# A change to a kernel

A Trainium2 kernel in raw Bass. Each change is traced through the code before it is run; then its result is given, and at the end why.

## The inputs

From the reference program:

~~~python
D_MODEL = 1024
BATCH = 1
SEQ = 1024
DEPTH = 1
DEC_BATCH = 8
DEC_SEQ = 1
PAST_LEN = 256
PAGE_SIZE = 128
N_HEADS = 8
HEAD_DIM = 64
ATT_WIDTH = N_HEADS * HEAD_DIM
IDX_HEADS = 4
IDX_DIM = 64
TOPK_MAX = 256
Q_BLOCK = 128
N_BUCKETS = 32
MAX_DISTANCE = 128
SSM_WIDTH = 512
GROUP = 16
N_GROUPS = SSM_WIDTH // GROUP
STATE_DIM = 64
DT_MIN = 0.001
DT_MAX = 0.1
D_FF = 4 * D_MODEL
CONV_W = 3
EPS = 1e-6
SPLITS = (ATT_WIDTH, ATT_WIDTH, ATT_WIDTH, IDX_HEADS * IDX_DIM, IDX_DIM, IDX_HEADS, SSM_WIDTH, D_MODEL, D_MODEL)
IN_WIDTH = sum(SPLITS)
kernel_name = "dsa_s5_gated_hybrid_step"
~~~

The reference program's inputs, by name, type and shape:

~~~text
x_prompt: float32 [1, 1024, 1024]
x_sample: float32 [8, 1, 1024]
cache_k: float32 [1, 20, 128, 8, 64]
cache_v: float32 [1, 20, 128, 8, 64]
cache_kidx: float32 [1, 20, 128, 64]
state_ssm_re: float32 [1, 8, 32, 64]
state_ssm_im: float32 [1, 8, 32, 64]
state_conv: float32 [1, 8, 2, 8192]
page_table: int32 [8, 2]
rel_bias: float32 [32, 8]
w_in: float32 [1, 1024, 4420]
g_pre_mix: float32 [1, 1024]
g_post_mix: float32 [1, 1024]
lam_re: float32 [1, 32, 64]
lam_im: float32 [1, 32, 64]
log_dt: float32 [1, 32]
b_re: float32 [1, 32, 64, 16]
b_im: float32 [1, 32, 64, 16]
c_re: float32 [1, 32, 16, 64]
c_im: float32 [1, 32, 16, 64]
d_skip: float32 [1, 512]
w_glu: float32 [1, 512, 512]
b_glu: float32 [1, 512]
w_att_out: float32 [1, 512, 1024]
w_ssm_out: float32 [1, 512, 1024]
w_o: float32 [1, 1024, 1024]
g_pre_ffn: float32 [1, 1024]
g_post_ffn: float32 [1, 1024]
w_up: float32 [1, 1024, 8192]
conv_w: float32 [1, 3, 8192]
conv_b: float32 [1, 8192]
w_down: float32 [1, 4096, 1024]
~~~

## The kernel

This version passes the check below. Parts that the changes do not touch are left out, as marked.

~~~python
# ... lines 1 to 4 stand in the diff
from concourse import mybir
ALU = mybir.AluOpType
ACT = mybir.ActivationFunctionType
AX = mybir.AxisListType
F32 = mybir.dt.float32
F32R = mybir.dt.float32r
I32 = mybir.dt.int32
P = 128
D = 1024
KD = D // P
NP = 1024
NS = 8
T = NP + NS
NT = NP // P
TILES = [(i * P, P) for i in range(NT)] + [(NP, NS)]
CH = T // 3
BANK = 512
H, HD = 8, 64
AW = H * HD
# ... lines 24 to 26 left out
SK = PAST + 1
STOPK = SK // 4
NB = 32
SW, GC, NG, ST = 512, 16, 32, 64
L = 8
NC = NP // L
# ... lines 33 to 35 left out
LATE_ROUNDS = 12
TAKEN = -3.4e38
HIDE = -1.0e30
Q0, K0, V0, QI0, KI0, U0, GA0, GS0 = 0, 512, 1024, 1536, 1792, 1860, 2372, 3396
def split3(pe, out, wh, wl, xh, xl, first, last):
    pe.matmul(out, wh, xh, start=first, stop=False)
# ... lines 42 to 50 stand in the diff
def thirds(ps, slot, m=P):
    return ps[0:m, 3 * slot:3 * slot + 3, 0:CH]
def as_thirds(ap):
    return ap.rearrange("p (c t) -> p c t", c=3)
def newton_rstd(dve, rstd, std, var, done, base=0):
    dve.reciprocal(rstd[:, :], std[:, :]).then_inc(done, 1)
# ... lines 57 to 65 left out
def phase_norm(nc, g):
    with ExitStack() as ctx:
        sb = lambda n, s, d=F32: ctx.enter_context(nc.sbuf_tensor(n, s, d))
# ... lines 69 to 77 left out
        sem = g.sem
# ... lines 79 to 83 left out
        xn_done, turned, hi_done, lo_done = (sem("n_" + s) for s in ("xn_done", "turned", "hi_done", "lo_done"))
        block = ctx.enter_context(nc.Block())
        @block.sync
        def _(sp):
            xv = g.x_prompt.rearrange("b (i p) d -> p (b i) d", p=P)
            sp.dma_start(gain[:, :], g.g_pre_mix.partition_broadcast(P)).then_inc(gain_in, 16)
            sp.dma_start(g.ident[:, :], g.c_ident).then_inc(ident_in, 16)
            for q, (a, b) in enumerate(groups):
# ... lines 92 to 95 left out
        def _(act):
# ... lines 97 to 113 left out
            for i, (t0, n) in enumerate(TILES):
# ... lines 115 to 119 left out
                act.wait_ge(turned, i + 1)
                act.activation(g.hT_h[:, :, t0:t0 + n],
                               psf[:, (i % 2) * 1024:(i % 2) * 1024 + 1024].rearrange(
                                   "p (k t) -> p k t", k=KD)[:, :, 0:n], ACT.Copy).then_inc(hi_done, 1)
        @block.vector
        def _(dve):
# ... lines 126 to 133 left out
            def low_part(i):
                t0, n = TILES[i]
                dve.wait_ge(hi_done, i + 1)
                dve.tensor_tensor(g.hT_l[:, :, t0:t0 + n],
                                  psf[:, (i % 2) * 1024:(i % 2) * 1024 + 1024].rearrange(
                                      "p (k t) -> p k t", k=KD)[:, :, 0:n],
                                  g.hT_h[:, :, t0:t0 + n].bitcast(F32), ALU.subtract).then_inc(lo_done, 1)
            for i, (_, n) in enumerate(TILES):
                for q, (a, _) in enumerate(groups):
                    if i == a:
                        norms(q)
                if i >= 2:
                    dve.wait_ge(turned, i - 1)
# ... lines 147 to 152 left out
        def _(pe):
            pe.wait_ge(ident_in, 16)
            for i, (_, n) in enumerate(TILES):
# ... lines 156 to 158 left out
                for k in range(KD):
                    o = (i % 2) * 1024 + k * P
                    mm = pe.transpose(psf[:, o:o + n], xn[0:n, i % 2, k * P:(k + 1) * P], g.ident[0:n, 0:n])
                mm.then_inc(turned, 1)
def phase_project(nc, g):
    with ExitStack() as ctx:
        sb = lambda n, s, d=F32: ctx.enter_context(nc.sbuf_tensor(n, s, d))
        ps, sem = g.ps, g.sem
        wst = sb("j_wst", [P, 2, KD, P])
        wh = sb("j_wh", [P, 2, KD, P], F32R)
        wl = sb("j_wl", [P, 2, KD, P], F32R)
# ... lines 170 to 192 left out
        s_done, rel_done, acc_done, dve_step = (sem("j_" + s) for s in ("s_done", "rel_done", "acc_done", "dve_step"))
# ... lines 194 to 202 left out
        def scores_of(u):
            return [s for s in range(4 * (u - SU), 4 * (u - SU) + 4) if 0 <= s < len(scores)]
# ... lines 205 to 207 left out
        def _(sp):
# ... lines 209 to 232 left out
            def tok_store(n):
# ... lines 234 to 236 left out
                if kind == "u":
                    dst = g.d_u.rearrange("(k l) c -> k l c", l=L)[:, :, m * P:(m + 1) * P]
                else:
                    dst = outs[kind][0].rearrange("(i p) c -> p i c", p=P)[:, :, m * P:(m + 1) * P]
                sp.dma_start(dst, tok[:, n % 2, :, :]).then_inc(tok_out[n % 2], 16)
                if m == 3:
                    q = n // 4
                    sp.wait_ge(sam_copied, q + 1)
                    dst = g.d_us if kind == "u" else outs[kind][1]
                    sp.dma_start(dst, tok_s[:, q, :]).then_inc(sam_out, 16)
# ... lines 247 to 267 left out
        def _(pool):
# ... lines 269 to 277 left out
            for n in range(len(tail)):
# ... lines 279 to 286 left out
                pool.tensor_copy(kvs[:, n // 4, n % 4, :], ring[:, u % 2, NP:T]).then_inc(kvs_done, 1)
        @block.scalar
        def _(act):
            def high(u, s, n, half):
                act.wait_ge(w_in[s], half)
                if not isinstance(u, int) or u >= 2:
                    act.wait_ge(unit_done, u - 1)
                act.activation(wh[:, s, :, 0:n], wst[:, s, :, 0:n], ACT.Copy).then_inc(w_hi, 1)
            def relu(s):
                i, _ = scores[s]
                n = (i + 1) * P
                act.wait_ge(s_done, s + 1)
# ... lines 299 to 307 left out
            for u in range(NLEAD):
                col, n, kind = units[u]
                for s in scores_of(u)[0:2]:
# ... lines 311 to 313 left out
                for s in scores_of(u)[2:]:
# ... lines 315 to 321 left out
                dst = {"qi": lambda: g.qiT[:, u, :], "kw": lambda: g.kwT[:, :], "q": lambda: g.qT[:, u - 3, :]}[kind]()
                if kind == "kw":
                    act.activation(as_thirds(g.kiT2[ID:P, :]), thirds(ps, u % 2, ID), ACT.Copy)
                act.activation(as_thirds(dst), thirds(ps, u % 2, n), ACT.Copy).then_inc(evac, 1)
# ... lines 326 to 365 left out
        def _(dve):
# ... lines 367 to 372 left out
            def top_rounds(n, last):
                while n > 0 and at[0] <= last:
# ... lines 375 to 390 left out
            for s, (i, h) in enumerate(scores):
# ... lines 392 to 404 left out
                top_rounds(2, i if h == JH - 1 else i - 1)
            top_rounds(10 ** 6, NT - 1)
        @block.tensor
        def _(pe):
            def unit(u, s, n):
# ... lines 410 to 422 stand in the diff
                if s >= 1:
                    pe.wait_ge(rel_done, s)
                else:
                    pe.wait_ge(kw_copied, 2)
                r = (h % 2) * ID
                keys = g.kwT if h % 2 == 0 else g.kiT2
                for c in range(0, (i + 1) * P, BANK):
                    n = min(BANK, (i + 1) * P - c)
                    mm = pe.matmul(psf[:, 6 * BANK + c:6 * BANK + c + n], g.qiT[r:r + ID, h // 2, i * P:(i + 1) * P],
                                   keys[r:r + ID, c:c + n], start=True, stop=True)
                mm.then_inc(s_done, 1)
            g.par.turn_lambda(pe, g)
            for u in range(NLEAD):
# ... lines 436 to 438 left out
                if u == 3:
                    pe.wait_ge(g.par.c_copied, 2)
                    pe.wait_ge(evac, 3)
                    for i, (t0, n) in enumerate(TILES):
                        o = (6 if i < 7 else 7) * BANK + (i if i < 7 else i - 7) * 68
                        mm = pe.transpose(psf[0:n, o:o + 68], g.kwT[:, t0:t0 + n], g.ident[0:68, 0:68])
# ... lines 445 to 448 left out
            def turn(n):
                u = TAIL0 + n
                kind = tail[n][2]
                pe.wait_ge(evac, u + 1)
                if n >= 1:
                    pe.wait_ge(tok_copied, n)
                    if n % 4 == 0:
                        pe.wait_ge(sam_copied, n // 4)
                else:
                    pe.wait_ge(rel_done, len(scores))
                for i in range(NT):
                    src = ring[:, u % 2, i:NP:L] if kind == "u" else ring[:, u % 2, i * P:(i + 1) * P]
                    o = 6 * BANK + i * P
                    mm = pe.transpose(psf[:, o:o + P], src, g.ident[:, :])
                mm.then_inc(tok_turned, 1)
                if n % 4 == 3:
                    pe.wait_ge(tok_copied, n + 1)
                    pe.wait_ge(kvs_done, kvs_count(n))
                    for m in range(4):
                        mm = pe.transpose(ps[0:NS, 6, m * P:(m + 1) * P], kvs[:, n // 4, m, :], g.ident[:, :])
                    mm.then_inc(sam_turned, 1)
            for n in range(len(tail)):
                u = TAIL0 + n
                unit(u, u % 2, P)
                if n:
                    turn(n - 1)
            turn(len(tail) - 1)
def over(ap, n):
    return ap.unsqueeze(len(ap.shape)).broadcast_to([*ap.shape, n])
# ... lines 478 to 480 left out
class SsmParameters:
    def __init__(self, nc, stack, sem):
        sb = lambda n, s, d=F32: stack.enter_context(nc.sbuf_tensor("r_" + n, s, d, side="right"))
# ... lines 484 to 507 left out
    def load_small(self, sp, g):
        for q, src in enumerate((g.lam_re, g.lam_im)):
            for half in range(2):
                sp.dma_start(self.lam_st[:, q, half, :], src).then_inc(self.par_in, 16)
# ... lines 512 to 516 left out
    def load_large(self, sp, g):
        for dst, lo_, hi_ in ((self.b_x, g.b_re, g.b_im), (self.b_s, g.b_im, g.b_re)):
            sp.dma_start(dst[0:ST, :, :], lo_.rearrange("g p c -> p g c")).then_inc(self.bc_in, 16)
            sp.dma_start(dst[ST:P, :, :], hi_.rearrange("g p c -> p g c")).then_inc(self.bc_in, 16)
        for q, (lo_, hi_) in enumerate(((g.c_re, g.c_im), (g.c_im, g.c_re))):
            for half, src in enumerate((lo_, hi_)):
                sp.dma_start(self.c_st[:, q, :, half * ST:(half + 1) * ST],
                             src.rearrange("(a g) c p -> (g c) a p", a=4)).then_inc(self.bc_in, 16)
    def sines(self, act):
        act.wait_ge(self.dve_par, 1)
        act.activation(self.value(8), self.value(6), ACT.Sin).then_inc(self.act_par, 1)
        act.activation(self.value(9), self.value(6), ACT.Sin, scale=0.5).then_inc(self.act_par, 1)
    def turn_lambda(self, pe, g):
        ps = g.ps
        pe.wait_ge(self.par_in, 16 * 8)
        for q in range(2):
            mm = pe.transpose(ps[:, 6, q * NG:(q + 1) * NG], self.lam_st[:, q, :, :].rearrange("g a p -> g (a p)"),
                              g.ident[0:NG, 0:NG])
        mm.then_inc(self.lam_turned, 1)
    def turn_c(self, pe, g):
        ps = g.ps
        pe.wait_ge(self.bc_in, 16 * 8)
        pe.wait_ge(self.lam_copied, 1)
        for q in range(2):
            for a in range(4):
                mm = pe.transpose(ps[:, 7 - q, a * P:(a + 1) * P], self.c_st[:, q, a, :], g.ident[:, :])
        mm.then_inc(self.c_turned, 1)
    def discretise(self, dve, g):
        ps, steps = g.ps, [0]
# ... lines 546 to 619 left out
        for dst, bank in ((self.c_x, 7), (self.c_s, 6)):
# ... lines 621 to 650 left out
def phase_ssm(nc, g):
    GB, NBATCH = 8, NG // 8
    US0 = 32
    with ExitStack() as ctx:
        sb = lambda n, s, d=F32: ctx.enter_context(nc.sbuf_tensor("s_" + n, s, d))
        ps, sem0 = g.ps, g.sem
        sem = lambda n: sem0("s_" + n)
# ... lines 658 to 668 left out
        kt, us_grp = low[0:GC, :, :, :], low[US0:US0 + NS, :, :, :]
# ... lines 670 to 688 left out
        y_done, y_gelu, y_turned, y_copied, last_turned, last_copied, last_out = (
            sem(n) for n in ("y_done", "y_gelu", "y_turned", "y_copied", "last_turned", "last_copied", "last_out"))
# ... lines 691 to 694 left out
        def _(sp):
# ... lines 696 to 703 left out
            for q, parts in enumerate(((g.state_re, g.state_im), (g.state_im, g.state_re))):
                for half, src in enumerate(parts):
                    rows = src.rearrange("s g p -> (s g) p").rearrange("(t r) p -> r t p", r=P)
                    sp.dma_start(st[:, :, q, half * ST:(half + 1) * ST], rows).then_inc(st_in, 16)
            sp.wait_ge(zeroed, 1)
            for b in range(NBATCH):
# ... lines 710 to 712 left out
                if b >= 2:
                    sp.wait_ge(y_done, b - 1)
                for l in range(L):
                    sp.dma_start(mi[l * GC:(l + 1) * GC, b % 2, :, l * GC:P],
                                 kt[:, :, 0:L - l, :].rearrange("c g l d -> c g (l d)")).then_inc(mi_in[b % 2], 16)
# ... lines 718 to 725 left out
        def _(pool):
# ... lines 727 to 746 left out
            def output_weights(b):
                gs, s = slice(b * GB, (b + 1) * GB), b % 2
                if b >= 2:
                    pool.wait_ge(y_done, b - 1)
# ... lines 751 to 754 left out
            def skip_weights(b):
# ... lines 756 to 759 left out
                pool.tensor_tensor(kt[:, :, 0, :], kt[:, :, 0, :], skip[:, :, :], ALU.add).then_inc(kt_ready, 1)
# ... lines 761 to 775 left out
        def _(act):
# ... lines 777 to 782 left out
            def u_copy(b):
                act.wait_ge(u_turned, b + 1)
                if b >= 2:
                    act.wait_ge(y_done, b - 1)
# ... lines 787 to 797 left out
            for b in range(NBATCH):
# ... lines 799 to 814 left out
                act.wait_ge(y_done, b + 1)
# ... lines 816 to 824 left out
                act.activation(g.gT[:, b, NP:T], ps[:, 7, 0:NS], ACT.Copy).then_inc(y_copied, 1)
# ... lines 826 to 829 left out
        def _(dve):
# ... lines 831 to 860 left out
            for b in range(NBATCH):
# ... lines 862 to 874 left out
                if b:
                    dve.wait_ge(y_done, b)
# ... lines 877 to 893 left out
        def _(pe):
# ... lines 895 to 921 left out
            for b in range(NBATCH):
# ... lines 923 to 963 left out
                mm.then_inc(y_done, 1)
                pe.wait_ge(y_gelu, b + 1)
                for l in range(L):
                    pe.transpose(psf[:, l * P:(l + 1) * P], y[:, l, :], g.ident[:, :])
                pe.transpose(ps[:, 7, 0:NS], ys[:, :], g.ident[0:NS, 0:NS]).then_inc(y_turned, 1)
            pe.wait_ge(x1_ready, 1)
            pe.transpose(ps[0:NG, 4, 0:P], x_last[:, :], g.ident[:, :])
            for t in range(2):
                mm = pe.transpose(ps[:, 5, t * P:(t + 1) * P],
                                  x1[:, 4 * t:4 * t + 4, :].rearrange("p s g -> p (s g)"), g.ident[:, :])
# ... lines 974 to 980 left out
def phase_glu(nc, g):
    with ExitStack() as ctx:
        sb = lambda n, s, d=F32: ctx.enter_context(nc.sbuf_tensor("l_" + n, s, d))
        ps, sem = g.ps, lambda n: g.sem("l_" + n)
        wst = sb("wst", [P, 4, SW])
        wh, wl = sb("wh", [P, 4, SW], F32R), sb("wl", [P, 4, SW], F32R)
        xh, xl = sb("xh", [P, 4, T], F32R), sb("xl", [P, 4, T], F32R)
# ... lines 988 to 1009 left out
        def _(act):
# ... lines 1011 to 1019 left out
            act.activation(xh[:, 0:2, :], g.gT[:, 0:2, :], ACT.Copy).then_inc(x_hi, 1)
            act.wait_ge(w_in, 16)
            act.activation(wh[:, :, :], wst[:, :, :], ACT.Copy).then_inc(w_hi, 1)
            act.activation(xh[:, 2:4, :], g.gT[:, 2:4, :], ACT.Copy).then_inc(x_hi, 1)
            for h in range(H):
# ... lines 1025 to 1027 left out
                act.activation(drow[:, h % 2, :], ps[:, 6 + h % 2, 0:DIST], ACT.Copy, scale=8.0).then_inc(d_copied, 1)
# ... lines 1029 to 1031 left out
        def _(dve):
            dve.wait_ge(c_in, 32)
            dve.tensor_copy(rel_rep[:, :, :], over(rel_t[:, :], P)).then_inc(rel_ready, 1)
            dve.wait_ge(x_hi, 1)
            dve.tensor_tensor(xl[:, 0:2, :], g.gT[:, 0:2, :], xh[:, 0:2, :].bitcast(F32), ALU.subtract).then_inc(x_lo, 1)
            dve.wait_ge(w_hi, 1)
            dve.tensor_tensor(wl[:, :, :], wst[:, :, :], wh[:, :, :].bitcast(F32), ALU.subtract).then_inc(w_lo, 1)
            dve.wait_ge(x_hi, 2)
            dve.tensor_tensor(xl[:, 2:4, :], g.gT[:, 2:4, :], xh[:, 2:4, :].bitcast(F32), ALU.subtract).then_inc(x_lo, 1)
# ... lines 1041 to 1046 left out
        def _(pe):
            pe.wait_ge(c_in, 32)
            pe.wait_ge(rel_ready, 1)
            for m in range(4):
# ... lines 1051 to 1057 left out
                if m:
                    project(pe, ps, m % 2, wh[:, :, cs], wl[:, :, cs], xh, xl, 4).then_inc(done, 1)
                    continue
                pe.wait_ge(w_lo, 1)
                for a in (0, 2):
                    pe.wait_ge(x_lo, a // 2 + 1)
                    mm = project(pe, ps, 0, wh[:, a:a + 2, cs], wl[:, a:a + 2, cs], xh[:, a:a + 2, :], xl[:, a:a + 2, :], 2,
                                 first=a == 0, last=a == 2)
                mm.then_inc(done, 1)
def phase_attention(nc, g):
    with ExitStack() as ctx:
# ... lines 1069 to 1075 stand in the diff
        nci = sb("nci", [P, P])
        mask01 = sb("mask01", [P, P + 2 * P])
        b31 = sb("b31", [P, H])
# ... lines 1079 to 1100 stand in the diff
        def bank(t):
            return TB + t % TRING
        @block.sync
        def _(sp):
            table = g.d_bias[:, P - 1:P - 1 + P * (DIST - 1)].rearrange("h (p m) -> p h m", m=DIST - 1)
# ... lines 1106 to 1109 left out
            sp.dma_start(vv[:, :, :], g.v_prompt.rearrange("(i p) c -> p i c", p=P)).then_inc(v_in, 16)
# ... lines 1111 to 1119 left out
        def _(pool):
            def mask_bias(n, e):
                i, m = divmod(n, 4)
                w, near = (i + 1) * P, min(2 * P, (i + 1) * P)
                if n:
                    pool.wait_ge(l_done, 2 * n + e - 1)
                if m == 0 and w > near:
                    if i == NT - 1:
                        pool.wait_ge(late, 2 * LATE_ROUNDS + 1)
# ... lines 1129 to 1139 stand in the diff
            mask_bias(0, 1)
            for n in range(NPAIR):
# ... lines 1142 to 1149 stand in the diff
                k, w = 2 * n + e, (n // 4 + 1) * P
# ... lines 1151 to 1179 stand in the diff
            dve.memset(mask01[:, P:2 * P], 0.0)
            dve.tensor_scalar(mask01[:, 0:P], nci[:, :], HIDE, None, ALU.mult)
            dve.tensor_scalar(mask01[:, 2 * P:3 * P], nci[:, :], HIDE, None, ALU.mult).then_inc(m_ready, 1)
            dve.tensor_scalar(b31[:, :], b31[:, :], 8.0, None, ALU.mult).then_inc(m_ready, 1)
            dve.wait_ge(m_ready, 2)
            dve.wait_ge(t_in, 16 * 2)
            dve.tensor_tensor(t8[:, :, :], t8[:, :, :], over(b31[:, :], 2 * P), ALU.subtract).then_inc(t_ready, 1)
            def logits(n, e):
# ... lines 1188 to 1195 stand in the diff
                dve.wait_ge(l_done, k + 1)
                dve.tensor_scalar(nmx[:, k:k + 1], mx[:, k:k + 1], -1.0, None, ALU.mult).then_inc(nmx_done, 1)
            def recip(n, e):
# ... lines 1199 to 1216 stand in the diff
                dve.max(m8[:, :], sc).then_inc(late, 1)
                dve.wait_ge(late, 2 * k + 1)
                dve.match_replace(out=sc, in_to_replace=m8[:, :], in_values=sc, imm_value=TAKEN).then_inc(late, 1)
                dve.wait_ge(late, 2 * k + 2)
# ... lines 1221 to 1240 stand in the diff
        def _(pe):
            def scores(n):
                i, m = divmod(n, 4)
                w = (i + 1) * P
                if n:
                    pe.wait_ge(l_done, 2 * n)
                for c in range(0, w, BANK):
                    nc_ = min(BANK, w - c)
                    for e in range(2):
                        r = e * HD
                        mm = pe.matmul(psf[:, e * 1024 + c:e * 1024 + c + nc_], g.qT[r:r + HD, m, i * P:(i + 1) * P],
                                       g.kT[r:r + HD, m, c:c + nc_], start=True, stop=True)
                        if c + nc_ == w:
                            mm.then_inc(s_done, 1)
            def turn(n):
                for f in range(1 + (n // 4 >= 4)):
# ... lines 1257 to 1292 stand in the diff
        sb = lambda n, s, d=F32: ctx.enter_context(nc.sbuf_tensor("a_" + n, s, d))
        ps, sem = g.ps, lambda n: g.sem("a_" + n)
        psf = ps[:, :, :].rearrange("p b c -> p (b c)")
        kk, vv = sb("k", [P, 2, 2, AW]), sb("v", [P, NS, 2, AW])
        vs = sb("vs", [NS, AW])
# ... lines 1298 to 1311 left out
        lg, dmsk = sb("lg", [BH, SK]), sb("dmsk", [BH, SK])
        mx, nmx, den, rden = (sb(n, [BH, 1]) for n in ("mx", "nmx", "den", "rden"))
# ... lines 1314 to 1325 left out
        k_turned, k_copied, lg_done, msk_done, msk_ready, bias_done, bias_ready, exp_done, p_ready, p_turned, p_copied, y_done, y_own, y_summed = (
            sem(n) for n in ("k_turned", "k_copied", "lg_done", "msk_done", "msk_ready", "bias_done", "bias_ready",
                             "exp_done", "p_ready", "p_turned", "p_copied", "y_done", "y_own", "y_summed"))
        dv, nmx_done, kc = sem("dve_step"), sem("nmx_done"), sem("kcol")
        block = ctx.enter_context(nc.Block())
        @block.sync
        def _(sp):
            for n, (dst, src) in enumerate(((own[:, :], g.c_own), (ownT32[:, :], g.c_own32), (ownT64[:, :], g.c_own64),
                                            (jsel[ID:ID + JH, :], g.c_jsel), (rel_t[:, :], g.rel_bias),
                                            (onehot[:, :], g.c_onehot_s), (hsel[:, :], g.c_headsel))):
                sp.dma_start(dst, src).then_inc(c_in, 16)
# ... lines 1337 to 1345 left out
        def _(pool):
# ... lines 1347 to 1350 left out
            for b in range(NS):
                for q in range(2):
                    pool.dma_start(vv[:, b, q, :], g.cache_v[bass.ds(pages[2 * b + q], 1), :, :].rearrange(
                        "a p c -> p (a c)")).then_inc(v_in[b], 16)
        @block.scalar
        def _(act):
            for b in range(NS):
# ... lines 1358 to 1361 left out
                act.activation(kxT[:, b % 2, PAST:SK], g.kwT[0:ID, NP + b:NP + b + 1], ACT.Copy).then_inc(kx_copied, 1)
            for b in range(NS):
# ... lines 1364 to 1368 left out
                act.activation(kTb[:, b % 2, :, PAST:SK], g.kT[:, :, NP + b:NP + b + 1], ACT.Copy).then_inc(k_copied, 1)
            act.wait_ge(nmx_done, 1)
            act.activation(lg[:, :], lg[:, :], ACT.Exp, bias=nmx[:, 0:1], accum_out=den[:, 0:1]).then_inc(exp_done, 1)
# ... lines 1372 to 1379 left out
        def _(dve):
# ... lines 1381 to 1387 left out
            for j in range(JH):
                r = (j % 2) * ID
                dve.tensor_copy(qmf[:, j:j + (NS * JH + JH) * (NS - 1) + 1:NS * JH + JH], g.qiT[r:r + ID, j // 2, NP:T])
            for h in range(H):
                r = (h % 2) * HD
                q = qb[r:r + HD, h // 2, :, :].rearrange("p b n -> p (b n)")
                ins = dve.tensor_copy(q[:, h:h + (BH + H) * (NS - 1) + 1:BH + H], g.qT[r:r + HD, h // 2, NP:T])
# ... lines 1395 to 1415 left out
            dve.tensor_scalar(nmx[:, :], mx[:, :], -1.0, None, ALU.mult).then_inc(nmx_done, 1)
# ... lines 1417 to 1419 left out
            dve.tensor_scalar(pself[:, :], ownT64[:, :], lg[:, PAST:SK], None, ALU.mult).then_inc(p_ready, 1)
            dve.wait_ge(y_done, 1)
            dve.tensor_tensor(yb[:, :].rearrange("p (h c) -> p h c", h=H), ps[0:BH, 1, :].rearrange("p (h c) -> p h c", h=H),
                              over(hsel[:, :], HD), ALU.mult).then_inc(y_own, 1)
# ... lines 1424 to 1428 left out
        def _(pe):
            pe.wait_ge(setup, 1)
            pe.wait_ge(c_in, 16 * 7)
            pe.matmul(ps[0:NS * JH, 7, 0:NS], jsel[ID:ID + JH, :], g.kwT[ID:ID + JH, NP:T], start=True, stop=True).then_inc(w_done, 1)
# ... lines 1433 to 1475 left out
            pe.transpose(ps[0:NS, 0, 2 * BH:3 * BH], pself[:, :], g.ident[0:BH, 0:BH]).then_inc(p_turned, 1)
# ... lines 1477 to 1483 left out
            mm.then_inc(y_done, 1)
# ... lines 1485 to 1490 left out
def phase_merge(nc, g):
    with ExitStack() as ctx:
        sb = lambda n, s, d=F32: ctx.enter_context(nc.sbuf_tensor("m_" + n, s, d))
        ps, sem = g.ps, lambda n: g.sem("m_" + n)
        wst = sb("wst", [P, 2, 8, P])
        wh, wl = sb("wh", [P, 2, 8, P], F32R), sb("wl", [P, 2, 8, P], F32R)
# ... lines 1497 to 1518 left out
        def _(pool):
            for m in range(8):
                s = m % 2
                pool.wait_ge(w_hi, m + 1)
                pool.tensor_tensor(wl[:, s, :, :], wst[:, s, :, :], wh[:, s, :, :].bitcast(F32), ALU.subtract).then_inc(w_lo, 1)
        @block.scalar
        def _(act):
            for m in range(9):
                if m < 8:
# ... lines 1528 to 1530 left out
                    act.activation(wh[:, m % 2, :, :], wst[:, m % 2, :, :], ACT.Copy).then_inc(w_hi, 1)
# ... lines 1532 to 1550 left out
        def _(pe):
            for m in range(8):
                s = m % 2
                pe.wait_ge(w_lo, m + 1)
                for q, (xh, xl) in enumerate(((g.ya_h, g.ya_l), (g.ys_h, g.ys_l))):
                    if m:
                        pe.wait_ge(prod, 2 * m - 1 + q)
                    project(pe, ps, q, wh[:, s, 4 * q:4 * q + 4, :], wl[:, s, 4 * q:4 * q + 4, :], xh, xl, 4).then_inc(done, 1)
def phase_out(nc, g):
    with ExitStack() as ctx:
        sb = lambda n, s, d=F32: ctx.enter_context(nc.sbuf_tensor("o_" + n, s, d))
        ps, sem = g.ps, lambda n: g.sem("o_" + n)
        psf = ps[:, :, :].rearrange("p b c -> p (b c)")
        wst = sb("wst", [P, 2, D])
        wh, wl = sb("wh", [P, KD, D], F32R), sb("wl", [P, KD, D], F32R)
# ... lines 1566 to 1573 left out
        w_hi, w_lo, g_in, done, z_done, ss_done, var_done, std_done, r_done, x2_done, xn_done, turned, hi_done, lo_done = (
            sem(n) for n in ("w_hi", "w_lo", "g_in", "done", "z_done", "ss_done", "var_done", "std_done", "r_done",
# ... lines 1576 to 1588 left out
        def _(sp):
# ... lines 1590 to 1607 left out
            for i, (t0, n) in enumerate(TILES):
                if i >= 2:
                    store(i - 2)
                src = g.x_prompt.rearrange("b t d -> (b t) d")[t0:t0 + n, :] if i < NT else \
                    g.x_sample.rearrange("b t d -> (b t) d")
                sp.dma_start(x[0:n, i % 2, :], src).then_inc(x_in[i % 2], 16)
# ... lines 1614 to 1619 left out
        def _(pool):
            for k in range(KD):
                pool.wait_ge(w_hi, k + 1)
                pool.tensor_tensor(wl[:, k, :], wst[:, k % 2, :], wh[:, k, :].bitcast(F32), ALU.subtract).then_inc(w_lo, 1)
        @block.scalar
        def _(act):
            for k in range(KD):
                act.wait_ge(w_in[k % 2], 16 * (k // 2 + 1))
                act.activation(wh[:, k, :], wst[:, k % 2, :], ACT.Copy).then_inc(w_hi, 1)
# ... lines 1629 to 1636 left out
            def high(i):
                t0, n = TILES[i]
                act.wait_ge(turned, i + 1)
                act.activation(g.xT_h[:, :, t0:t0 + n], psf[:, 4 * BANK:6 * BANK].rearrange(
                    "p (k t) -> p k t", k=KD)[:, :, 0:n], ACT.Copy).then_inc(hi_done, 1)
# ... lines 1642 to 1664 left out
        def _(dve):
# ... lines 1666 to 1674 left out
            def low(i):
                t0, n = TILES[i]
                dve.wait_ge(hi_done, i + 1)
                dve.tensor_tensor(g.xT_l[:, :, t0:t0 + n], psf[:, 4 * BANK:6 * BANK].rearrange(
                    "p (k t) -> p k t", k=KD)[:, :, 0:n], g.xT_h[:, :, t0:t0 + n].bitcast(F32), ALU.subtract).then_inc(lo_done, 1)
# ... lines 1680 to 1690 left out
            for i in range(9):
# ... lines 1692 to 1701 left out
                if i:
                    dve.wait_ge(turned, i)
# ... lines 1704 to 1711 left out
        def _(pe):
            def turn(i):
                n = rows(i)
                pe.wait_ge(xn_done, i + 1)
                if i:
                    pe.wait_ge(lo_done, i)
                for k in range(KD):
                    o = 4 * BANK + k * P
                    mm = pe.transpose(psf[:, o:o + n], xn[0:n, k * P:(k + 1) * P], g.ident[0:n, 0:n])
                mm.then_inc(turned, 1)
# ... lines 1722 to 1749 left out
def phase_ffn(nc, g):
    with ExitStack() as ctx:
        sb = lambda n, s, d=F32: ctx.enter_context(nc.sbuf_tensor("f_" + n, s, d))
        ps, sem = g.ps, lambda n: g.sem("f_" + n)
        wst = sb("wst", [P, 2, 8 * P])
        wh, wl = sb("wh", [P, 2, 8 * P], F32R), sb("wl", [P, 2, 8 * P], F32R)
# ... lines 1756 to 1774 left out
        def _(sp):
            def load(j, s, it, q):
                if not isinstance(j, int) or j >= 2:
                    sp.wait_ge(w_lo, j - 1)
                if q < 4:
                    src = up_v[:, :, bass.ds(up_cols(it, q), P)]
                    dst = wst[:, s, :].rearrange("p (k n) -> p k n", k=KD)
                else:
                    src = down_v[:, bass.ds((it - 1) * 2, 2), (q - 4) * BANK:(q - 3) * BANK]
                    dst = wst[:, s, :].rearrange("p (k n) -> p k n", k=2)
                sp.dma_start(dst, src).then_inc(w_in[s], 16)
# ... lines 1786 to 1799 left out
        def _(pool):
            def low(j, s):
                pool.wait_ge(w_hi, j + 1)
                pool.tensor_tensor(wl[:, s, :], wst[:, s, :], wh[:, s, :].bitcast(F32), ALU.subtract).then_inc(w_lo, 1)
            def keep_cols(it, q):
# ... lines 1805 to 1807 left out
                pool.tensor_copy(keep[:, :, tile], up[:, q % 2, NP:NP + 10].unsqueeze(2)).then_inc(kept_cols, 1)
# ... lines 1809 to 1825 left out
        def _(act):
            def high(it, q):
# ... lines 1828 to 1840 left out
                act.activation(wh[:, s, :], wst[:, s, :], ACT.Copy).then_inc(w_hi, 1)
# ... lines 1842 to 1893 left out
        def _(dve):
# ... lines 1895 to 1905 left out
            def product(it, r, par):
                m = it * 2 + r
                dve.wait_ge(gelu, m + 1)
                dve.wait_ge(conv, m * 2 + 2)
                dve.tensor_tensor(acc[:, 0, :], acc[:, 0, :], acc[:, 1, :], ALU.mult).then_inc(prod, 1)
# ... lines 1911 to 1947 left out
        def _(pe):
# ... lines 1949 to 1982 left out
            for r in range(10):
                bank, o = (6 + r // 4, (r % 4) * P) if r < 8 else (0, (r - 8) * P)
                mm = pe.transpose(ps[0:FT, bank, o:o + P], keep[:, r, :], g.ident[:, :])
            mm.then_inc(k_turned, 1)
def phase_final(nc, g):
    with ExitStack() as ctx:
        sb = lambda n, s, d=F32: ctx.enter_context(nc.sbuf_tensor("y_" + n, s, d))
        ps, sem = g.ps, lambda n: g.sem("y_" + n)
# ... lines 1991 to 1997 left out
        g_in, turned, ss_done, var_done, std_done, r_done, y_scaled, y_done = (
# ... lines 1999 to 2003 left out
        def _(sp):
            sp.dma_start(gain[:, :], g.g_post_ffn.partition_broadcast(P)).then_inc(g_in, 16)
            def store(i):
                t0, n = TILES[i]
                sp.wait_ge(y_done, i + 1)
                dst = g.y_prompt[t0:t0 + n, :] if i < NT else g.y_sample
# ... lines 2010 to 2130 left out
    def sem(name):
        taken.append(nc.alloc_semaphore(name))
        return taken[-1]
    g.sem = sem
# ... lines 2135 to 2137 left out
        g.ps = ctx.enter_context(nc.psum_tensor("ps", [P, 8, BANK], F32))
        g.ident = place(ctx, "ident", [P, P])
# ... lines 2140 to 2202 left out
def kernel(**inputs):
# ... lines 2204 to 2210 left out
    outs = {n: nc.dram_tensor("out_" + n, shape, F32, kind="ExternalOutput").ap() for n, shape, _ in _OUTS}
# ... lines 2212 to 2214 left out
~~~

## The check

Each version is built for the chip and then run in the instruction-level simulator with its race detector on. The run must end, and the outputs must be finite and agree with the reference within bounds. A version can fail by a data race, a semaphore race, a deadlock, NaN or inf, wrong values, a read of memory that it has not written, or a refusal by the build. The simulator fills memory that was never written with NaN and refuses most reads of bytes that still belong to an earlier tile.

## Change 1, to the kernel above

~~~diff
--- before.py
+++ after.py
@@ -1,4 +1,5 @@
 from contextlib import ExitStack
+import itertools
 import math
 import numpy as np
 import concourse.bass as bass
@@ -42,9 +43,9 @@
     pe.matmul(out, wh, xl, start=False, stop=False)
     return pe.matmul(out, wl, xh, start=False, stop=last)
 def project(pe, ps, slot, wh, wl, xh, xl, kt, m=P, first=True, last=True):
-    for k in range(kt):
-        for n, (w, x) in enumerate(((wh, xh), (wh, xl), (wl, xh))):
-            for c in range(3):
+    for c in range(3):
+        for k in range(kt):
+            for n, (w, x) in enumerate(((wh, xh), (wh, xl), (wl, xh))):
                 mm = pe.matmul(ps[0:m, 3 * slot + c, 0:CH], w[:, k, 0:m], x[:, k, c * CH:(c + 1) * CH],
                                start=(first and k == 0 and n == 0), stop=(last and k == kt - 1 and n == 2))
     return mm
@@ -410,13 +411,13 @@
                 pe.wait_ge(w_lo, u + 1)
                 if not isinstance(u, int) or u >= 2:
                     pe.wait_ge(evac, u - 1)
-                for k in range(KD):
-                    if isinstance(u, int) and k % 2 == 0 and k // 2 < len(scores_of(u)):
-                        score(scores_of(u)[k // 2])
+                for c, k in itertools.product(range(3), range(KD)):
+                    step = c * KD + k
+                    if isinstance(u, int) and step % 6 == 0 and step // 6 < len(scores_of(u)):
+                        score(scores_of(u)[step // 6])
                     for q, (w, x) in enumerate(((wh, g.hT_h), (wh, g.hT_l), (wl, g.hT_h))):
-                        for c in range(3):
-                            mm = pe.matmul(ps[0:n, 3 * s + c, 0:CH], w[:, s, k, 0:n], x[:, k, c * CH:(c + 1) * CH],
-                                           start=(k == 0 and q == 0), stop=(k == KD - 1 and q == 2))
+                        mm = pe.matmul(ps[0:n, 3 * s + c, 0:CH], w[:, s, k, 0:n], x[:, k, c * CH:(c + 1) * CH],
+                                       start=(k == 0 and q == 0), stop=(k == KD - 1 and q == 2))
                 mm.then_inc(unit_done, 1)
             def score(s):
                 i, h = scores[s]
@@ -1069,7 +1070,7 @@
         sb = lambda n, s, d=F32: ctx.enter_context(nc.sbuf_tensor("t_" + n, s, d))
         ps, sem = g.ps, lambda n: g.sem("t_" + n)
         psf = ps[:, :, :].rearrange("p b c -> p (b c)")
-        NLG = 6
+        NLG = 4
         NPAIR = NT * H // 2
         TB, TRING, YB = 4, 3, 7
         vv = sb("v", [P, NT, AW])
@@ -1079,22 +1080,34 @@
         t8 = sb("t8", [P, H, 2 * P])
         mb = sb("mb", [P, 2, NP])
         lg = sb("lg", [P, NLG, NP])
-        pt = sb("pt", [P, 2, NP])
+        pt = sb("pt", [P, 2, 2, NP])
+        rq = sb("rq", [P, 2, 2, HD])
+        rb = sb("rb", [P, 2, P])
+        yn = sb("yn", [P, 2, P])
         m8 = sb("m8", [P, 8])
         mx, nmx, den, rden = (sb(n, [P, NT * H]) for n in ("mx", "nmx", "den", "rden"))
         v_in, c_in, t_in, t_ready, m_ready, mb_done = (
             sem(n) for n in ("v_in", "c_in", "t_in", "t_ready", "m_ready", "mb_done"))
-        s_done, l_done, nmx_done, e_done, r_done, p_done, turned, y_done, yh_done, yl_done = (
-            sem(n) for n in ("s_done", "l_done", "nmx_done", "e_done", "r_done", "p_done", "turned", "y_done",
-                             "yh_done", "yl_done"))
+        s_done, l_done, nmx_done, e_done, r_done, rq_done, rm_done, rb_done, turned, y_done, yn_done, yh_done, yl_done = (
+            sem(n) for n in ("s_done", "l_done", "nmx_done", "e_done", "r_done", "rq_done", "rm_done", "rb_done", "turned", "y_done",
+                             "yn_done", "yh_done", "yl_done"))
         pt_done = [sem(f"pt_done{e}") for e in range(2)]
         late, tab_in, kx_in = (sem(n) for n in ("late", "tab_in", "kx_in"))
         block = ctx.enter_context(nc.Block())
         masks = [mask01[:, 0:P], mask01[:, P:3 * P]] + list(g.mask)
         halves = [(n, e, f) for n in range(NPAIR) for f in range(1 + (n // 4 >= 4)) for e in range(2)]
         turn_no = {k: t for t, k in enumerate(halves)}
+        def copier(n, e, f):
+            return 1 if (e, f) == (1, 0) else 0
         def copies(n, e, f):
-            return sum(1 for k in halves[:turn_no[n, e, f] + 1] if k[1] == e)
+            return sum(1 for k in halves[:turn_no[n, e, f] + 1] if copier(*k) == copier(n, e, f))
+        def half(n, e, f):
+            js = blocks(n, f)
+            return pt[:, n % 2, e, js[0] * P:(js[-1] + 1) * P], ps[:, bank(turn_no[n, e, f]), 0:len(js) * P]
+        def y_cols(n):
+            return ps[:, YB, (n % 2) * 2 * P:(n % 2) * 2 * P + P]
+        def r_cols(n):
+            return ps[:, YB, (n % 2) * 2 * P + P:(n % 2) * 2 * P + 2 * P]
         def blocks(n, f):
             i = n // 4
             return range(4 * f, min(i + 1, 4 * f + 4))
@@ -1129,11 +1142,6 @@
                     pool.tensor_copy(mb[:, e, 0:w - near], masks[i][:, 0:w - near])
                 pool.tensor_tensor(mb[:, e, w - near:w], masks[i][:, w - near:w], t8[:, 2 * m + e, 2 * P - near:],
                                    ALU.add).then_inc(mb_done, 1)
-            def scale(n, e):
-                k, w = 2 * n + e, (n // 4 + 1) * P
-                pool.wait_ge(r_done, k + 1)
-                pool.tensor_scalar(lg[:, k % NLG, 0:w], lg[:, k % NLG, 0:w], rden[:, k:k + 1], None,
-                                   ALU.mult).then_inc(p_done, 1)
             pool.wait_ge(m_ready, 2)
             pool.wait_ge(t_ready, 1)
             mask_bias(0, 0)
@@ -1142,8 +1150,10 @@
                 if n + 1 < NPAIR:
                     mask_bias(n + 1, 0)
                     mask_bias(n + 1, 1)
-                scale(n, 0)
-                scale(n, 1)
+                pool.wait_ge(r_done, 2 * n + 2)
+                if n >= 2:
+                    pool.wait_ge(rm_done, n - 1)
+                pool.tensor_copy(rq[:, n % 2, :, :], over(rden[:, 2 * n:2 * n + 2], HD)).then_inc(rq_done, 1)
         @block.scalar
         def _(act):
             def probs(n, e):
@@ -1151,29 +1161,35 @@
                 act.wait_ge(nmx_done, k + 1)
                 act.activation(lg[:, k % NLG, 0:w], lg[:, k % NLG, 0:w], ACT.Exp,
                                bias=nmx[:, k:k + 1], accum_out=den[:, k:k + 1]).then_inc(e_done, 1)
-            def pt_copy(n, f):
-                js = blocks(n, f)
-                t = turn_no[n, 0, f]
-                act.wait_ge(turned, t + 1)
-                if f == 0 and n:
-                    act.wait_ge(y_done, n)
-                act.activation(pt[:, 0, js[0] * P:(js[-1] + 1) * P], ps[:, bank(t), 0:len(js) * P],
-                               ACT.Copy).then_inc(pt_done[0], 1)
+            def pt_copy(n, e, f):
+                dst, src = half(n, e, f)
+                act.wait_ge(turned, turn_no[n, e, f] + 1)
+                if n >= 2:
+                    act.wait_ge(y_done, n - 1)
+                act.activation(dst, src, ACT.Copy).then_inc(pt_done[0], 1)
+            def r_copy(n):
+                act.wait_ge(rm_done, n + 1)
+                if n >= 2:
+                    act.wait_ge(yn_done, n - 1)
+                act.activation(rb[:, n % 2, :], r_cols(n), ACT.Copy).then_inc(rb_done, 1)
             def y_high(n):
                 i, m = divmod(n, 4)
-                act.wait_ge(y_done, n + 1)
-                act.activation(g.ya_h[:, m, i * P:(i + 1) * P], ps[:, YB, 0:P], ACT.Copy).then_inc(yh_done, 1)
-            for n in range(NPAIR + 3):
+                act.wait_ge(yn_done, n + 1)
+                act.activation(g.ya_h[:, m, i * P:(i + 1) * P], yn[:, n % 2, :], ACT.Copy).then_inc(yh_done, 1)
+            for n in range(NPAIR + 4):
                 if n < NPAIR:
                     probs(n, 0)
-                if n >= 3:
-                    y_high(n - 3)
-                if 2 <= n < NPAIR + 2:
-                    pt_copy(n - 2, 0)
+                if 1 <= n < NPAIR + 1:
+                    pt_copy(n - 1, 0, 0)
                 if n < NPAIR:
                     probs(n, 1)
-                if 2 <= n < NPAIR + 2 and (n - 2) // 4 >= 4:
-                    pt_copy(n - 2, 1)
+                if 1 <= n < NPAIR + 1 and (n - 1) // 4 >= 4:
+                    pt_copy(n - 1, 0, 1)
+                    pt_copy(n - 1, 1, 1)
+                if 1 <= n < NPAIR + 1:
+                    r_copy(n - 1)
+                if 3 <= n < NPAIR + 3:
+                    y_high(n - 3)
         @block.vector
         def _(dve):
             dve.wait_ge(c_in, 32)
@@ -1188,8 +1204,8 @@
                 k, w = 2 * n + e, (n // 4 + 1) * P
                 dve.wait_ge(s_done, k + 1)
                 dve.wait_ge(mb_done, k + 1)
-                if n >= 3:
-                    dve.wait_ge(turned, turn_no[n - 3, e, 1 if (n - 3) // 4 >= 4 else 0] + 1)
+                if n >= 2:
+                    dve.wait_ge(turned, turn_no[n - 2, e, 1 if (n - 2) // 4 >= 4 else 0] + 1)
                 dve.tensor_tensor_reduce(out=lg[:, k % NLG, 0:w], in0=psf[:, e * 1024:e * 1024 + w],
                                          in1=mb[:, e, 0:w], scale=0.125, scalar=-3.0e38, op0=ALU.add, op1=ALU.max,
                                          accum_out=mx[:, k:k + 1]).then_inc(l_done, 1)
@@ -1199,18 +1215,24 @@
                 k = 2 * n + e
                 dve.wait_ge(e_done, k + 1)
                 dve.reciprocal(rden[:, k:k + 1], den[:, k:k + 1]).then_inc(r_done, 1)
-            def pt_copy(n, f):
-                js = blocks(n, f)
-                t = turn_no[n, 1, f]
-                dve.wait_ge(turned, t + 1)
-                if f == 0 and n:
-                    dve.wait_ge(y_done, n)
-                dve.tensor_copy(pt[:, 1, js[0] * P:(js[-1] + 1) * P], ps[:, bank(t), 0:len(js) * P]).then_inc(pt_done[1], 1)
+            def pt_copy(n):
+                dst, src = half(n, 1, 0)
+                dve.wait_ge(turned, turn_no[n, 1, 0] + 1)
+                if n >= 2:
+                    dve.wait_ge(y_done, n - 1)
+                dve.tensor_copy(dst, src).then_inc(pt_done[1], 1)
+            def y_norm(n):
+                dve.wait_ge(y_done, n + 1)
+                if n >= 2:
+                    dve.wait_ge(yh_done, n - 1)
+                    dve.wait_ge(yl_done, n - 1)
+                dve.wait_ge(rb_done, n + 1)
+                dve.tensor_tensor(yn[:, n % 2, :], y_cols(n), rb[:, n % 2, :], ALU.mult).then_inc(yn_done, 1)
             def y_low(n):
                 i, m = divmod(n, 4)
                 dve.wait_ge(yh_done, n + 1)
                 o = g.ya_h[:, m, i * P:(i + 1) * P]
-                dve.tensor_tensor(g.ya_l[:, m, i * P:(i + 1) * P], ps[:, YB, 0:P], o.bitcast(F32),
+                dve.tensor_tensor(g.ya_l[:, m, i * P:(i + 1) * P], yn[:, n % 2, :], o.bitcast(F32),
                                   ALU.subtract).then_inc(yl_done, 1)
             def late_round(k):
                 sc = g.mask[NT - 3]
@@ -1221,20 +1243,19 @@
                 if k == LATE_ROUNDS - 1:
                     dve.tensor_scalar(sc, sc, -3.2e38, HIDE, ALU.is_gt, ALU.mult).then_inc(late, 1)
                     dve.wait_ge(late, 2 * k + 3)
-            for n in range(NPAIR + 3):
+            for n in range(NPAIR + 4):
                 if n < NPAIR:
                     logits(n, 0)
                     logits(n, 1)
-                if n >= 3:
-                    y_low(n - 3)
-                if 2 <= n < NPAIR + 2:
-                    pt_copy(n - 2, 0)
+                if 1 <= n < NPAIR + 1:
+                    pt_copy(n - 1)
                 if n < NPAIR:
                     recip(n, 0)
-                if 2 <= n < NPAIR + 2 and (n - 2) // 4 >= 4:
-                    pt_copy(n - 2, 1)
-                if n < NPAIR:
                     recip(n, 1)
+                if 2 <= n < NPAIR + 2:
+                    y_norm(n - 2)
+                if n >= 4:
+                    y_low(n - 4)
                 if 0 <= n - (NPAIR - 6 - LATE_ROUNDS) < LATE_ROUNDS:
                     late_round(n - (NPAIR - 6 - LATE_ROUNDS))
         @block.tensor
@@ -1257,36 +1278,44 @@
                     for e in range(2):
                         k, t = 2 * n + e, turn_no[n, e, f]
                         if f == 0:
-                            pe.wait_ge(p_done, k + 1)
+                            pe.wait_ge(e_done, k + 1)
                         if t >= TRING:
                             was = halves[t - TRING]
-                            pe.wait_ge(pt_done[was[1]], copies(*was))
+                            pe.wait_ge(pt_done[copier(*was)], copies(*was))
                         for q, j in enumerate(blocks(n, f)):
                             mm = pe.transpose(ps[:, bank(t), q * P:(q + 1) * P], lg[:, k % NLG, j * P:(j + 1) * P],
                                               g.ident[:, :])
                         mm.then_inc(turned, 1)
+            def spread(n):
+                pe.wait_ge(rq_done, n + 1)
+                if n >= 2:
+                    pe.wait_ge(rb_done, n - 1)
+                pe.matmul(r_cols(n), rq[:, n % 2, :, :].rearrange("p e d -> p (e d)"), g.ident[:, :],
+                          start=True, stop=True).then_inc(rm_done, 1)
             def weigh(n):
                 i, m = divmod(n, 4)
-                last = 1 if i >= 4 else 0
-                for e in range(2):
-                    pe.wait_ge(pt_done[e], copies(n, e, last))
+                for f in range(1 + (i >= 4)):
+                    for e in range(2):
+                        pe.wait_ge(pt_done[copier(n, e, f)], copies(n, e, f))
                 if n == 0:
                     pe.wait_ge(v_in, 16)
-                else:
-                    pe.wait_ge(yl_done, n)
+                if n >= 2:
+                    pe.wait_ge(yn_done, n - 1)
                 for j in range(i + 1):
                     for e in range(2):
                         r, h = e * HD, 2 * m + e
-                        mm = pe.matmul(ps[r:r + HD, YB, 0:P], vv[:, j, h * HD:(h + 1) * HD],
-                                       pt[:, e, j * P:(j + 1) * P], start=(j == 0), stop=(j == i), skip_group_check=True)
+                        mm = pe.matmul(y_cols(n)[r:r + HD, :], vv[:, j, h * HD:(h + 1) * HD],
+                                       pt[:, n % 2, e, j * P:(j + 1) * P], start=(j == 0), stop=(j == i),
+                                       skip_group_check=True)
                 mm.then_inc(y_done, 1)
-            for n in range(NPAIR + 3):
+            for n in range(NPAIR + 2):
                 if n < NPAIR:
                     scores(n)
-                if n >= 3:
-                    weigh(n - 3)
-                if 2 <= n < NPAIR + 2:
-                    turn(n - 2)
+                if n >= 2:
+                    weigh(n - 2)
+                if 1 <= n < NPAIR + 1:
+                    turn(n - 1)
+                    spread(n - 1)
 def phase_sample(nc, g):
     BH = NS * H
     with ExitStack() as ctx:
~~~

### Trace

1. The diff, hunk by hunk.
- Imports: `itertools` is added.
- `project`: the loop order becomes c, k, n. Banks 3*slot+c.
- `unit`: the order becomes c, k, q, with `score` interleaved at every sixth step. Banks 3*s+c.
- Attention declarations: `NLG` 6 to 4, `pt` gains a pair slot, new `rq`, `rb`, `yn`, new semaphores `rq_done`, `rm_done`, `rb_done`, `yn_done`; `p_done` goes. New helpers `copier`, `half`, `y_cols`, `r_cols`, the last two in bank 7.
- Pool: `scale` goes; a broadcast copy of `rden` into `rq` comes.
- ACT: new `pt_copy`, `r_copy`; `y_high` reads `yn`; the schedule moves.
- DVE: `logits` waits on pair n-2; `pt_copy` shrinks; `y_norm` is new; `y_low` reads `yn`; the schedule moves.
- PE: `turn` waits `e_done`; `spread` is new; `weigh` uses `y_cols` and waits `yn_done`; the schedule moves.

2. `project` and `unit`. Does the new order break accumulation? Each c has its own bank; its first matmul is still k=0 with n (or q)=0, and its last k=7, q=2. One bank is finished before the next begins. In `glu`, the call with `first=a == 0` returns to each bank without a start, and the bits set by the a=0 call stand, since no other start hits those banks between. `step` runs 0 to 23, so multiples of 6 give 0, 6, 12, 18: four scores, as k = 0, 2, 4, 6 gave. `score` writes banks 6 and 7, not 0 to 5. This closes.

3. Space. The `lg` cut frees 2*4096 = 8192 bytes per partition. `pt` adds 2*4096 = 8192; `rq` adds 2*2*64*4 = 1024, `rb` 1024, `yn` 1024. Net growth is 3072 bytes. The total before is not printed in full, so no sum can be formed.

4. `lg` slots. `k % 4` with k=2n+e gives pair n the slots of pair n-2. `dve.wait_ge(turned, turn_no[n - 2, e, ...] + 1)` covers the last transpose of that half. For n=2, e=0: turn_no[0,0,0]=0, so the wait is turned >= 1, from PE's `turn(0)` in its trip 1. The slot is safe.

5. The transpose ring. For i<4 there are two halves a pair; for i>=4 four, in order (f0,e0), (f0,e1), (f1,e0), (f1,e1). Only (e,f)=(1,0) goes to DVE. `copies` counts by copier. ACT issues (0,0), (0,1), (1,1) of a pair, which matches the halves order restricted to copier 0. At n=16, (1,1) waits for the copy of (0,0) of the same pair, issued on ACT before it. The ring closes.

6. `rq` and `spread`. Pool writes `rq[:, n % 2]` after r_done >= 2n+2 and, from n=2, after rm_done >= n-1, that is `spread(n-2)`. `spread` multiplies the transpose of `rq` by identity: rows e*64..e*64+63 of `r_cols` hold the reciprocal for head e along queries, the layout `y_cols` has. Both operands are F32 in SBUF and the output is PSUM. The values are right.

7. Bank 7 sharing. `y_cols` takes columns 0-127 or 256-383, `r_cols` 128-255 or 384-511. `weigh(n)` waits only `yn_done >= n-1`, so `weigh(1)` waits for no `y_norm(0)`, and PE may write bank 7 while DVE reads it. The Trainium skill's PSUM page says that two engines on one bank and quadrant collide even at disjoint columns. The starts themselves are harmless: PE completes matmuls in order, each `weigh` or `spread` ends its groups before the next one starts, and the two heads' groups within one `weigh` lie in different quadrants. What remains is a possible bank conflict, dependent on timing.

8. The DVE waits, first trips. Trip n issues `logits(n,*)`, `pt_copy(n-1)`, two `recip`, `y_norm(n-2)`, then `y_low(n-4)`.
- Trip 2: `y_norm(0)` waits y_done 1 and rb_done 1. PE's `weigh(0)` is in trip 2 and ACT's `r_copy(0)` in trip 1. Met.
- Trip 3: `y_norm(1)` waits y_done 2 and rb_done 2; `weigh(1)` is in PE trip 3, `r_copy(1)` in ACT trip 2. Met.
- Trip 4: `y_norm(2)` meets `if n >= 2`, so it executes `dve.wait_ge(yh_done, n - 1)` with value 1 and `dve.wait_ge(yl_done, n - 1)` with value 1.

9. Can yl_done be 1 at that point? The sole printed increment is in `y_low`: `ALU.subtract).then_inc(yl_done, 1)`. `y_low` is called only under `if n >= 4: y_low(n - 4)`, so `y_low(0)` is issued in trip 4, after `y_norm(2)`. Before trip 4 no `y_low` has run, and yl_done is 0. yh_done does reach 1, since ACT's `y_high(0)` in its trip 3 needs only yn_done 1. But the yl wait stands in DVE's own stream ahead of the increment that would meet it. No other engine increments `yl_done`. DVE stops for ever there.

10. A middle trip confirms that the gap is structural: at trip 16, `y_norm(14)` wants yl_done >= 13, while trips 4 to 15 would have issued `y_low(0)` to `y_low(11)`, 12 in all. The last `y_norm(31)` in trip 33 wants 30 with 29 issued. The count is one short at every trip from 4.

11. Consequences at trip 4. `logits(4,*)` and the copies before the wait are done; `logits(5,*)` never is. PE's `scores(6)` needs l_done 12, ACT's `probs(5,0)` needs nmx_done 11, Pool's `mask_bias(6,0)` needs l_done 11; all stall. The block cannot end.

12. Remaining places. `rb` reuse waits yn_done n-1, ordered against `y_norm(n-2)`. `pt[:, n % 2]` reuse waits y_done n-1, which covers `weigh(n-2)`. Removing `scale` leaves `lg` unnormalised, and `y_norm` supplies the factor after the weighting, which is algebraically equal. None of these fails.

13. Forecast. Two faults stand: the unordered same-bank use of bank 7, which depends on timing, and the wait in `y_norm(2)` for an increment issued later on the same queue, which is certain on every schedule and falls at DVE trip 4. The run is expected to stop in the attention phase with DVE waiting on `yl_done >= 1`. A bank conflict reported in trips 2 to 4 is the less certain alternative.

Verdict before the run: it deadlocks (chance of passing: 2 in 100).

### Result

The version failed with a data race.

~~~text
PsumBankConflict: PSUM bank conflict (core 0): PE WRITE(ps) and the earlier Activation READ(ps) both use PSUM bank 7, partitions 0-31, and nothing orders them: the earlier instruction is Activation instruction #217 and engine PE is only synchronized with Activation instructions through #215.
Prior Instruction I-5864 : ACT Activation wait:S[t_rm_done]>=1 out=[dt.float32@t_rb_set:[[256, 128], [1, 128]]] in=[dt.float32@ps_set+3712:[[4096, 128], [1, 128]], 0, 1, 0] func=ActivationFunctionType.Copy  update:S[t_rb_done]++1
Current Instruction I-7230 :  PE Matmult wait:S[t_v_in]>=16 out=[dt.float32@ps_set+3584:[[4096, 64], [1, 128]]] in=[dt.float32@t_pt_set:[[4096, 128], [1, 128]], dt.float32@t_v_set:[[4096, 128], [1, 64]]] start_tensor_calc=True stop_tensor_calc=True tile_size=(128, 64) tile_position=(0, 0) 
~~~

## Trying a fix

Step 7 found the shared bank 7; the message shows its ACT side. Element 3712 is `r_cols(0)`, read by `r_copy(0)`; 3584 is `y_cols(0)`, written by `weigh(0)` without a wait on `rb_done`. Steps 8 to 10 found the second fault, the `yl_done` wait, mended here too.

~~~diff
--- before.py
+++ after.py
@@ -1253,8 +1253,8 @@
                     recip(n, 0)
                     recip(n, 1)
+                if n >= 4:
+                    y_low(n - 4)
                 if 2 <= n < NPAIR + 2:
                     y_norm(n - 2)
-                if n >= 4:
-                    y_low(n - 4)
                 if 0 <= n - (NPAIR - 6 - LATE_ROUNDS) < LATE_ROUNDS:
                     late_round(n - (NPAIR - 6 - LATE_ROUNDS))
@@ -1289,6 +1289,6 @@
             def spread(n):
                 pe.wait_ge(rq_done, n + 1)
-                if n >= 2:
-                    pe.wait_ge(rb_done, n - 1)
+                if n:
+                    pe.wait_ge(yn_done, n)
                 pe.matmul(r_cols(n), rq[:, n % 2, :, :].rearrange("p e d -> p (e d)"), g.ident[:, :],
                           start=True, stop=True).then_inc(rm_done, 1)
@@ -1300,6 +1300,5 @@
                 if n == 0:
                     pe.wait_ge(v_in, 16)
-                if n >= 2:
-                    pe.wait_ge(yn_done, n - 1)
+                pe.wait_ge(rb_done, n + 1)
                 for j in range(i + 1):
                     for e in range(2):
~~~

Bank 7 becomes one chain: `spread(n)`, `r_copy(n)`, `weigh(n)`, `y_norm(n)`, `spread(n+1)`. The new waits ask for `y_norm(n-1)`, whose inputs stand earlier in PE's trip n+1, and for `r_copy(n)` from ACT's trip n+1, so no cycle appears. With `y_low(n-4)` first, `y_norm(n-2)` finds `yl_done` at n-3, exactly its count. No space is added. Faults in later phases, partly left out, remain the main risk. Chance of passing: 88 in 100.

The patched version passed the check.

The run confirms the patch as a whole; it was not run on a chip, and no run tested any of the three hunks alone. The patch supplies the order in bank 7 that the code lacked, and it puts the increment of `yl_done` ahead of the wait that needs it. The only overlap in bank 7 that it removes is overlap that the bank rule forbids: `spread(n)` waits for `y_norm(n-1)` and `weigh(n)` for `r_copy(n)`, and the alternating column ranges of `y_cols` and `r_cols` never made it safe for two engines to use the bank at once. The printed code shows no further place to mend.

## Why change 1 failed

What decides the case is that an order must exist between different engines for each PSUM bank and quadrant; it comes from the check's message and the Trainium skill's PSUM page. The kernel before the change also shared bank 7, but `pe.wait_ge(yl_done, n)`, behind `y_low`'s wait on `yh_done`, covered both readers. For the second fault, a wait cannot be met by an increment that follows it in its own queue. A chip would be exposed to the conflict too: by that page, overlapping accesses raise `PSUM_COLLISION` and mostly corrupt the read.

The trace in hindsight. Step 7 found the right bank and rule but tested only `weigh(1)` against DVE's `y_norm(0)`. It never paired PE with the new ACT reader, `act.activation(rb[:, n % 2, :], r_cols(n), ACT.Copy)`. ACT issues `pt_copy(0, 0, 0)` before `r_copy(0)` in trip 1, so PE's wait on `pt_done[0]` does not reach the later read. The pair that step 7 did name is unordered as well; no run reported it.

Step 2 gives the last matmul of each bank as k=7. That holds for `unit`; in the printed calls of `project`, `kt` is 4 or 2, so the last k of a call is 3 or 1. Its conclusion about accumulation is not affected.

Step 13 then ranked the conflict as "less certain" because it depends on timing. The checker objects to a missing order, which is fixed by the code, and trip 2 comes before the stop at DVE trip 4.

The deadlock of steps 8 to 10 recounts correctly, though the failing version was not run to that point. The patched version does not have it, since `y_low(n - 4)` now precedes `y_norm(n - 2)`.

To carry over. When a change puts a second result into a PSUM bank that another engine reads, pair every access to that bank with every access by another engine to the same bank and quadrant, reads against reads included, and find the wait that orders them, whatever the columns. Treat a missing order in an early trip as met before a deadlock in a later one.
